# A change to a kernel

A Trainium2 kernel in raw Bass. Each change is traced through the code before it is run; then its result is given, and at the end why.

## The inputs

From the reference program:

~~~python
D_MODEL = 1024
BATCH = 1
SEQ = 1024
DEPTH = 1
DEC_BATCH = 1
DEC_SEQ = 512
PAST_LEN = 128
PLE_DIM = 256
ATTN_WIDTH = D_MODEL // 2
LRU_WIDTH = D_MODEL - ATTN_WIDTH
N_HEADS = 8
HEAD_V = ATTN_WIDTH // N_HEADS
HEAD_QK = HEAD_V // 2
ATTN_SCALE = HEAD_QK ** -0.5
Q_BLOCK = 128
N_BUCKETS = 32
MAX_DIST = 128
LRU_BLOCKS = 8
LRU_BW = LRU_WIDTH // LRU_BLOCKS
LRU_C = 8.0
CONV_W = 4
CONV_LEFT = 2
IN_COLS = 4 * ATTN_WIDTH + 2 * LRU_WIDTH
EPS = 1e-6
kernel_name = "hybrid_diffattn_rglru_encoder"
_drawn_inputs = setup_inputs
def setup_inputs(seed: int = 0) -> dict:
    key = jax.random.key(seed)
    ks = jax.random.split(key, 32)
    f32 = jnp.float32
    nrm = lambda k, s, sc: jax.random.normal(k, s, f32) * sc
    a0 = jax.random.uniform(ks[20], (DEPTH, 2, LRU_WIDTH), f32, 0.9, 0.999)
    s0 = a0 ** (1.0 / LRU_C)
    lru_lambda = jnp.log(s0) - jnp.log1p(-s0)
    return {
        "x_prompt": nrm(ks[0], (BATCH, SEQ, D_MODEL), 1.0),
        "x_sample": nrm(ks[1], (DEC_BATCH, DEC_SEQ, D_MODEL), 1.0),
        "p_prompt": nrm(ks[2], (DEPTH, BATCH, SEQ, PLE_DIM), 1.0),
        "p_sample": nrm(ks[3], (DEPTH, DEC_BATCH, DEC_SEQ, PLE_DIM), 1.0),
        "g_norm": 1.0 + nrm(ks[4], (DEPTH, D_MODEL), 0.02),
        "w_in": nrm(ks[5], (DEPTH, D_MODEL, IN_COLS), D_MODEL ** -0.5),
        "q_norm": 1.0 + nrm(ks[6], (DEPTH, HEAD_QK), 0.02),
        "k_norm": 1.0 + nrm(ks[7], (DEPTH, HEAD_QK), 0.02),
        "lam_q1": nrm(ks[8], (DEPTH, HEAD_QK), 0.1),
        "lam_k1": nrm(ks[9], (DEPTH, HEAD_QK), 0.1),
        "lam_q2": nrm(ks[10], (DEPTH, HEAD_QK), 0.1),
        "lam_k2": nrm(ks[11], (DEPTH, HEAD_QK), 0.1),
        "sub_norm": 1.0 + nrm(ks[12], (DEPTH, HEAD_V), 0.02),
        "rel_bias": nrm(ks[13], (N_BUCKETS, N_HEADS), 0.5),
        "conv_w": nrm(ks[14], (DEPTH, CONV_W, LRU_WIDTH), CONV_W ** -0.5),
        "conv_b": nrm(ks[15], (DEPTH, LRU_WIDTH), 0.01),
        "w_a": nrm(ks[16], (DEPTH, 2, LRU_BLOCKS, LRU_BW, LRU_BW), LRU_BW ** -0.5),
        "b_a": nrm(ks[17], (DEPTH, 2, LRU_WIDTH), 0.1),
        "w_x": nrm(ks[18], (DEPTH, 2, LRU_BLOCKS, LRU_BW, LRU_BW), LRU_BW ** -0.5),
        "b_x": nrm(ks[19], (DEPTH, 2, LRU_WIDTH), 0.1),
        "lru_lambda": lru_lambda,
        "w_out": nrm(ks[21], (DEPTH, ATTN_WIDTH + LRU_WIDTH, D_MODEL), (ATTN_WIDTH + LRU_WIDTH) ** -0.5),
        "w_ple": nrm(ks[22], (DEPTH, PLE_DIM, D_MODEL), PLE_DIM ** -0.5),
        "w_pg": nrm(ks[23], (DEPTH, D_MODEL, D_MODEL), D_MODEL ** -0.5),
        "g_ple": 1.0 + nrm(ks[24], (DEPTH, D_MODEL), 0.02),
    }
def setup_inputs(seed=0):
    import zlib
    import numpy as np
    out = dict(_drawn_inputs(seed))
    spreads = {}
    factors = {'g_norm': 4.446,
     'q_norm': 8.0,
     'k_norm': 8.0,
     'lam_q1': 5.955,
     'lam_k1': 8.0,
     'lam_q2': 2.747,
     'lam_k2': 4.581,
     'sub_norm': 31.708,
     'b_a': 7.87,
     'b_x': 6.099,
     'g_ple': 34.016,
     'conv_b': 5.393}
    for name, (base, spread) in spreads.items():
        noise = np.random.default_rng([zlib.crc32(name.encode()), seed]).standard_normal(out[name].shape)
        drawn = base * np.exp(spread * noise) if base else spread * noise
        out[name] = __import__('jax').numpy.asarray(drawn.astype(out[name].dtype))
    for name, factor in factors.items():
        out[name] = (out[name] * factor).astype(out[name].dtype)
    return out
~~~

## The kernel

This version passes the check below. Parts that the changes do not touch are left out, as marked.

~~~python
from contextlib import ExitStack
import numpy as np
import concourse.bass as bass
from concourse import mybir
F32 = mybir.dt.float32
F32R = mybir.dt.float32r
ALU = mybir.AluOpType
ACT = mybir.ActivationFunctionType
AX = mybir.AxisListType
ds = bass.ds
P = 128
D = 1024
KC = D // P
LONG, SHORT = 1024, 512
T = LONG + SHORT
NT = T // P
NB = T // 512
HEADS, HV, HQ = 8, 64, 32
A = HEADS * HV
W = D - A
# ... lines 21 to 27 left out
NBUCKET = 32
LINE = 2048
# ... lines 30 to 33 left out
def bias_buckets():
    rel = (LONG - 1 - np.arange(LINE)).astype(np.int64)
    half, exact = NBUCKET // 2, NBUCKET // 4
    n = np.abs(rel)
    nf = np.maximum(n, 1).astype(np.float32)
    large = exact + (np.log(nf / np.float32(exact)) / np.float32(np.log(128 / exact))
                     * np.float32(half - exact)).astype(np.int32)
    large = np.minimum(large, half - 1)
    b = np.where(rel > 0, half, 0) + np.where(n < exact, n, large)
    return (np.arange(NBUCKET)[:, None] == b[None, :]).astype(np.float32)
def encoder_layer(nc, x, p_in, g_norm, w_in, norms, lams, rel_bias, onehot, chan, w_a, w_x,
                  w_out, w_ple, w_pg, g_ple, out):
    ctx = ExitStack()
    def sem(name):
        return ctx.enter_context(nc.semaphore(name))
    def dram(name, shape, dt):
        return nc.dram_tensor(name, shape, dt, kind="Internal").ap()
    z_ch = dram("z_ch", [13 * P, T], F32)
    qk_t = dram("qk_t", [2, 2, A, T], F32)
    v_tok = dram("v_tok", [T, A], F32)
    mix_t = dram("mix_t", [2, W, T], F32)
    hpart = dram("hpart", [T, D], F32)
    o_tok = dram("o_tok", [T, A], F32)
    line_d = dram("line_d", [HEADS, LINE], F32)
    with ctx:
        def sb(name, shape, dt=F32, at=ctx):
            return at.enter_context(nc.sbuf_tensor(name, shape, dt))
        def psum(name, shape, dt=F32, at=ctx):
            return at.enter_context(nc.psum_tensor(name, shape, dt))
        ident = sb("ident", [P, P])
# ... lines 64 to 75 left out
        u_hi = sb("u_hi", [P, KC, T], F32R, phase1)
        u_lo = sb("u_lo", [P, KC, T], F32R, phase1)
        z_stage = sb("z_stage", [P, NB, 512], F32, phase1)
        sq_junk = z_stage
        wB_hi = [sb("wB_hi", [P, KC, 512], F32R, phase1)]
        alias = ExitStack()
        wB_raw = [sb("wB_raw", [P, KC, 512], F32, alias)]
        alias.close()
        wB_lo = [sb("wB_lo", [P, KC, 512], F32R, phase1)]
# ... lines 85 to 89 left out
        wA_hi = sb("wA_hi", [P, 3, KC, P], F32R, phase1)
        alias = ExitStack()
        wA_raw = sb("wA_raw", [P, 3, KC, P], F32, alias)
        alias.close()
        wA_lo = sb("wA_lo", [P, 3, KC, P], F32R, phase1)
# ... lines 95 to 97 left out
        ph1a = ExitStack()
        x_sb = sb("x_sb", [P, 4, D], F32, ph1a)
        u_tok = sb("u_tok", [P, 2, D], F32, ph1a)
        gnB = sb("gnB", [P, D], F32, ph1a)
        x_junk = sb("x_junk", [P, D], F32, ph1a)
        ssx = sb("ssx", [P, 4], F32, ph1a)
        msx = sb("msx", [P, 4], F32, ph1a)
        rsx = sb("rsx", [P, 4], F32, ph1a)
# ... lines 106 to 113 stand in the diff
        alias = ExitStack()
        wB_raw.append(sb("wK_raw", [P, KC, 512], F32, alias))
        alias.close()
        wB_lo.append(sb("wK_lo", [P, KC, 512], F32R, ph1c))
        wB_hi.append(sb("wK_hi", [P, KC, 512], F32R, ph1c))
        ph1c.close()
        wB_hi.append(wB_hi[0])
        wB_lo.append(wB_lo[0])
# ... lines 122 to 140 left out
        wa_hi = sb("wa_hi", [P, LC, D], F32R)
        early = ExitStack()
        wa_raw = sb("wa_raw", [P, LC, D], F32, early)
        early.close()
        wa_lo = sb("wa_lo", [P, LC, D], F32R)
        oT_sb = sb("oT_sb", [P, 512])
        sso = sb("sso", [P, HEADS])
        mso = sb("mso", [P, HEADS])
        rso = sb("rso", [P, HEADS])
# ... lines 150 to 174 left out
        wl_hi = sb("wl_hi", [P, LC, D], F32R, phase2)
        alias = ExitStack()
        wl_raw = sb("wl_raw", [P, LC, D], F32, alias)
        alias.close()
        wl_lo = sb("wl_lo", [P, LC, D], F32R, phase2)
# ... lines 180 to 187 left out
        wg_hi = sb("wg_hi", [P, KC, D], F32R, phase3)
        sg = sb("sg", [P, D], F32, phase3)
        e_sb = sb("e_sb", [P, D], F32, phase3)
        wp_hi = sb("wp_hi", [P, PC, D], F32R, phase3)
        early = ExitStack()
        wp_raw = sb("wp_raw", [P, PC, D], F32, early)
        early.close()
        wp_lo = sb("wp_lo", [P, PC, D], F32R, phase3)
        gpB = sb("gpB", [P, D], F32, phase3)
        p_sb = sb("p_sb", [P, PC, P], F32, phase3)
        fill1 = sb("fill1", [P, 256], F32, phase3)
        h_hi = sb("h_hi", [P, KC, P], F32R, phase3)
        h_lo = sb("h_lo", [P, KC, P], F32R, phase3)
# ... lines 201 to 203 left out
        fill2 = sb("fill2", [P, 3 * 512 + WIDE - 2 * D - 2 * PLE - A], F32, phase3)
# ... lines 205 to 208 left out
        h_sb = sb("h_sb", [P, 2, D], F32, phase3)
        hp_sb = sb("hp_sb", [P, 2, D], F32, phase3)
        x_rd = sb("x_rd", [P, D], F32, phase3)
# ... lines 212 to 216 left out
        wg_raw = sb("wg_raw", [P, KC, D], F32, early)
        early.close()
        wg_lo = sb("wg_lo", [P, KC, D], F32R, phase3)
        phase3.close()
        pp1 = ExitStack()
        uT_ps = psum("uT_ps", [P, 3, 512], F32, pp1)
        b_ps = psum("b_ps", [P, 3, 512], F32, pp1)
        qT_ps = psum("qT_ps", [P, 2, 4, P], F32, pp1)
        pp1.close()
        pp2 = ExitStack()
        s_ps = psum("s_ps", [P, 2, LONG], F32, pp2)
        w_ps = psum("w_ps", [P, LONG // P, P], F32, pp2)
        o_ps = psum("o_ps", [P, 2, 512], F32, pp2)
        pp2.close()
        pp3 = ExitStack()
        h_ps = psum("h_ps", [P, 2, 512], F32, pp3)
        t_ps = psum("t_ps", [P, KC, P], F32, pp3)
# ... lines 234 to 240 stand in the diff
        x_in = [sem(f"x_in{s}") for s in range(4)]
        x_sq = sem("x_sq"); x_ms = sem("x_ms"); x_rs = sem("x_rs"); u_done = sem("u_done")
        uT_done = sem("uT_done"); uhi_done = sem("uhi_done"); ulo_done = sem("ulo_done")
        wA_in = [sem(f"wA_in{s}") for s in range(3)]
        wAhi_done = sem("wAhi_done"); wAlo_done = sem("wAlo_done")
        z_mm = sem("z_mm"); z_sig = sem("z_sig"); z_evac = sem("z_evac"); z_out = [sem(f"z_out{s}") for s in range(NB)]
        wB_in = [sem(f"wB_in{g}") for g in range(3)]
        wBhi_done = sem("wBhi_done"); wBlo_done = [sem("wBlo_gp"), sem("wBlo_dve")]
# ... lines 249 to 295 left out
            return sum(fill_count(j) for j in range(n + 1))
        def half_out_at(n):
            blk, head, u, qt = STEPS[n]
            return u and qt == 5 if head == 0 else qt == (5 if u else 3)
        def halves_out(n):
            return sum(half_out_at(j) for j in range(n))
        IN_STEPS = 16
        WG_ORDER = [2, 3, 0, 1, 4, 5, 6, 7]
# ... lines 304 to 310 stand in the diff
        LASTM = 3 * (LC - 1) + 1
        XR = (0, 2, 5, 8)
        def z_row(m):
            return m + 1 if m == LASTM + 1 else m
        def x_columns(b):
            return slice(5 + LONG, 5 + T) if b == 0 else slice(2 + 512 * (b - 1), 2 + 512 * b)
        def staged(i):
            return sum(1 for m, b in ZB[:i] if m not in XR)
        STAGED = staged(len(ZB)) // NB
# ... lines 320 to 323 left out
        def z_stored(m):
            last = {}
            for i, zb in enumerate(ZB):
                if zb[0] == m:
                    last[staged(i) % NB] = staged(i) // NB + 1
# ... lines 329 to 332 left out
        ROWS = [slice(0, 64), slice(64, 128)]
        def unit_at(g):
            return g // UNITS_C, g // NB % 2, g % NB
        def unit_columns(b):
            at = (0, 512, YS)[b]
            return slice(at, at + 512)
        def unit_banks(g):
            if g % 2 == 0 or g >= UNITS_C * LC - NB:
                return uT_ps[:, 0, :], uT_ps[:, 1, :]
            return uT_ps[:, 2, :], qT_ps[:, 0, :, :].rearrange("p a b -> p (a b)")
        def units_to(c, e):
            return UNITS_C * c + NB * (e + 1)
# ... lines 345 to 351 stand in the diff
        STEPS = [(2 * h + u, h, u, qt) for h, u in BLOCKS for qt in range(UNITS[u][0] // P)]
        FIRST = [STEPS.index((2 * h + u, h, u, 0)) for h, u in BLOCKS]
        NSTEP = len(STEPS)
        @block.sync
        def _(sp):
            for s in range(2):
                sp.sem_inc(v_out[s], 16)
                sp.sem_inc(qh_out[s], 32)
                sp.sem_inc(fin[f"y_out{s}"], 16)
            def load_x(n):
                if n >= 4:
                    sp.wait_ge(u_done, n - 3)
                sp.dma_start(x_sb[:, n % 4, :], x[n * P:(n + 1) * P, :]).then_inc(x_in[n % 4], 16)
            def load_wA(m):
                if m >= 3:
                    sp.wait_ge(z_mm, z_blocks_to(m - 3))
                sp.dma_start(wA_raw[:, m % 3, :, :],
# ... lines 369 to 386 stand in the diff
                         ).then_inc(const_in, 16)
            load_x(8)
            load_x(9)
            load_wA(2)
            load_x(10)
            load_x(11)
            def store_z(i):
                m, b = ZB[i]
                if m in XR:
                    return
                slot = staged(i) % NB
                sp.wait_ge(z_evac, i + 1)
                sp.dma_start(z_ch[z_row(m) * P:(z_row(m) + 1) * P, b * 512:(b + 1) * 512], z_stage[:, slot, :]
                             ).then_inc(z_out[slot], 16)
# ... lines 401 to 413 left out
            def load_gate(c):
# ... lines 415 to 419 left out
                sp.dma_start(G_[:, 0:LONG], z_ch[row:row + P, TOK0:T]).then_inc(lru_g_in, 16)
                sp.dma_start(G_[:, YS:YS + SHORT], z_ch[row:row + P, 0:TOK0]).then_inc(lru_g_in, 16)
            def store_lru(c):
                row = c * P
                sp.wait_ge(lruhi_done, c + 1)
                sp.wait_ge(lrulo_done, c + 1)
                for part, tile in ((0, lru_hi), (1, lru_lo)):
                    sp.dma_start(mix_t[part, row:row + P, TOK0:T], tile[:, 0:LONG].bitcast(F32)).then_inc(lru_out, 16)
                    sp.dma_start(mix_t[part, row:row + P, 0:TOK0], tile[:, YS:YS + SHORT].bitcast(F32)
                                 ).then_inc(lru_out, 16)
            def load_wB(g, j):
                sp.dma_start(wB_raw[g][:, 2 * j:2 * j + 2, :],
                             w_in.rearrange("(k p) c -> p k c", p=P)[:, 2 * j:2 * j + 2, g * A:(g + 1) * A]
# ... lines 433 to 449 stand in the diff
                r = 9 * c + 8
                store_z(r)
                load_wA(3 * c + 5)
                if c:
                    store_lru(c - 1)
                load_gate(c)
                store_z(r + 1)
                store_z(r + 2)
                store_z(r + 3)
                if c < LC - 2:
                    load_wA(3 * c + 6)
                store_z(r + 4)
# ... lines 462 to 465 left out
                store_z(r + 5)
                swap_rows(c + 1)
                store_z(r + 6)
                if c < LC - 2:
                    load_wA(3 * c + 7)
                store_z(r + 7)
# ... lines 472 to 474 left out
                store_z(r + 8)
            store_z(35)
# ... lines 477 to 498 left out
            def load_bias(h):
                sp.dma_start(bias_at[h % 2][:], bass.AP(tensor=line_d.tensor, offset=h * LINE,
                                                        ap=[[1, P], [1, WIDE]])).then_inc(bias_in[h % 2], 16)
            def load_stack(u, h):
                n_tok, first = UNITS[u]
                for part in range(2):
                    for tile, which, at in ((q_tile(u, h % 2), 0, 2 * part), (q_tile(u, h % 2), 0, 2 * part + 1),
                                            (k_tile(u, h % 2), 1, part), (k_tile(u, h % 2), 1, 2 + part)):
                        sp.dma_start(tile[HQ * at:HQ * at + HQ, :, :].bitcast(F32),
                                     bass.AP(tensor=qk_t.tensor,
                                             offset=((2 * which + part) * A + h * HV) * T + first,
                                             ap=[[T, HQ], [HQ * T, 2], [1, n_tok]])
# ... lines 511 to 513 left out
            for t in range(NT):
                if t == 3:
# ... lines 516 to 518 left out
                    sp.wait_ge(line_out, 16)
# ... lines 520 to 574 left out
            for b in range(NB):
# ... lines 576 to 581 left out
            for n in range(NSTEP - 8):
# ... lines 583 to 585 left out
                if u == 0 and qt == 0 and head + 2 < HEADS:
                    sp.wait_ge(s_mm, 2 * (n + 4))
                    load_stack(0, head + 2)
                if u == 0 and qt == 3 and head and head % 2 == 0:
                    store_o(1, head // 2 - 1)
                    if head // 2 + 1 < HEADS // 2:
# ... lines 592 to 595 left out
                if u and qt == 4 and head + 2 < HEADS:
# ... lines 597 to 600 left out
                if u and qt == 4 and head == HEADS - 2:
                    sp.wait_ge(s_mm, 2 * (n + 4))
                    load_wg(0)
                if u and qt == 3 and head % 2 and head + 1 < HEADS:
# ... lines 605 to 634 left out
            store_o(0, HEADS // 2 - 1)
# ... lines 636 to 652 left out
            store_o(1, HEADS // 2 - 1)
# ... lines 654 to 656 left out
            sp.dma_start(gpB[:], bass.AP(tensor=g_ple.tensor, offset=0, ap=[[0, P], [1, D]])
# ... lines 658 to 660 left out
            def tail_io(n, s, i):
# ... lines 662 to 676 left out
                else:
                    for b in range(2):
                        c = slice(512 * b, 512 * b + 512)
# ... lines 680 to 686 left out
        def _(gp):
            gp.memset(ident[:], 0.0).then_inc(ident_done, 1)
            gp.memset(neghalf[:], -0.5).then_inc(ident_done, 1)
            gp.wait_ge(ident_done, 2)
            gp.affine_select(out=ident[:], in_=ident[:], compare_op=ALU.not_equal, fill=1.0, base=0,
# ... lines 692 to 697 left out
            def x_scale(n):
                rsqrt(n, ssx[:, n % 4:n % 4 + 1], msx[:, n % 4:n % 4 + 1], rsx[:, n % 4:n % 4 + 1], 1, D,
# ... lines 700 to 705 left out
                gp.wait_ge(sig_done, units_to(c, e))
                gp.wait_ge(y_done, c + 1)
                gp.tensor_tensor(gated[e][:], gated[e][:], Y[:], ALU.mult).then_inc(iy_done, 1)
            def wB_low(g, pieces):
                for j in pieces:
                    gp.wait_ge(wBhi_done, 4 * g + j + 1)
                    gp.tensor_tensor(wB_lo[g][:, 2 * j:2 * j + 2, :], wB_raw[g][:, 2 * j:2 * j + 2, :],
                                     wB_hi[g][:, 2 * j:2 * j + 2, :].bitcast(F32), ALU.subtract
# ... lines 714 to 722 stand in the diff
            steps = [0]
            def step(ins):
                steps[0] += 1
                ins.then_inc(soft_step, 1)
                gp.wait_ge(soft_step, steps[0])
            spv = [sp_w[:, j, :].rearrange("p (a b) -> p a b", b=2) for j in range(4)]
            gp.wait_ge(lam_exp, 2)
            step(gp.tensor_scalar(spv[2], spv[1], 2.0, None, ALU.add))
# ... lines 731 to 741 left out
            gp.tensor_scalar(rate[:], spv[0], LRU_C, None, ALU.mult).then_inc(soft_step, 1)
            gp.tensor_scalar(nrate[:], spv[0], -LRU_C, None, ALU.mult).then_inc(soft_step, 1)
# ... lines 744 to 767 left out
            def combine(n):
# ... lines 769 to 771 left out
                gp.tensor_tensor(two, two, ratio[:, n % 4:n % 4 + 1].to_broadcast([P, n_tok - split_at(n)]),
# ... lines 773 to 775 left out
            def wa_low(k, b):
                c = slice(512 * b, 512 * b + 512)
# ... lines 778 to 790 left out
            def o_scale(n):
                rsqrt(n, sso[:], mso[:], rso[:], HEADS, HV, fin["o_red"], fin["o_ms"], fin["o_rs"])
# ... lines 793 to 814 left out
            def tail(n, s, i):
# ... lines 816 to 821 left out
                if n == NT - 1:
                    gp.wait_ge(fin["esq"], n + 2)
                    gp.tensor_scalar(mse[:, 2:3], sse[:, 2:3], 1.0 / D, EPS, ALU.mult, ALU.add
# ... lines 825 to 827 left out
                    gp.tensor_scalar(mse[:, 3:4], sse[:, 3:4], 1.0 / D, mse[:, 2:3], ALU.mult, ALU.add
                                     ).then_inc(fin["ems"], 1)
                    gp.wait_ge(fin["ems"], n + 2)
                    gp.tensor_tensor(rse[:, s:s + 1], mse[:, 3:4], neghalf[:, 0:1], ALU.pow).then_inc(fin["ers"], 1)
                    return
                rsqrt(n, sse[:, s:s + 1], mse[:, s:s + 1], rse[:, s:s + 1], 1, D, fin["esq"], fin["ems"], fin["ers"],
                      1)
                gp.wait_ge(fin["t_done"], n + 1)
                gp.tensor_tensor(h_sb[:, s, :], h_sb[:, s, :], e_sb[:], ALU.add).then_inc(fin["y_done"], 1)
            for n in range(NT):
# ... lines 838 to 843 stand in the diff
                if n:
                    act.wait_ge(x_sq, n)
                act.activation(x_junk[:], x_sb[:, n % 4, :], ACT.Square, accum_out=ssx[:, n % 4:n % 4 + 1]
                               ).then_inc(x_sq, 1)
            def split_u(n):
                act.wait_ge(uT_done, n + 1)
                act.activation(u_hi[:, :, n * P:(n + 1) * P], uT_slot(n).rearrange("p (k t) -> p k t", t=P),
                               ACT.Copy).then_inc(uhi_done, 1)
# ... lines 852 to 856 left out
            def line_up(b):
                act.wait_ge(line_ps, b + 1)
                act.activation(line_st[:, b * 512:(b + 1) * 512], line_bank(b), ACT.Copy).then_inc(line_sb, 1)
# ... lines 860 to 873 left out
            def z_sigmoid(i):
                if ZB[i][0] in XR:
                    return
                act.wait_ge(z_mm, i + 1)
                n = staged(i)
                if n >= NB:
                    act.wait_ge(z_out[n % NB], 16 * (n // NB))
                act.activation(z_stage[:, n % NB, :], b_ps[:, i % NB, :], ACT.Sigmoid).then_inc(z_sig, 1)
            def decays(c, e):
                u = 2 * c + e
                act.wait_ge(sig_done, units_to(c, e))
                if u == 0:
# ... lines 886 to 891 stand in the diff
                act.activation(TH[:], R_[:], ACT.Tanh, scale=rate[:, c, e:e + 1]).then_inc(th_done, 1)
                act.wait_ge(a_done, u + 1)
                act.wait_ge(th_done, u + 1)
                act.activation(R_[:], A_[:], ACT.Square).then_inc(asq_done, 1)
            def root(c, e):
                act.wait_ge(m_done, 2 * c + e + 1)
                act.activation(TH[:], TH[:], ACT.Sqrt).then_inc(sqrt_done, 1)
            def wB_high(g, pieces):
                act.wait_ge(wB_in[g], 64)
# ... lines 901 to 927 stand in the diff
                act.wait_ge(lru_done, c + 1)
                act.activation(lru_hi[:], G_[:], ACT.Copy).then_inc(lruhi_done, 1)
            for c in range(LC - 1):
                r = 9 * c + 8
                g = UNITS_C * c
                sig(g)
                wA_high(3 * c + 4)
                sig(g + 1)
                if c:
                    lru_high(c - 1)
                z_sigmoid(r)
                sig(g + 2)
                z_sigmoid(r + 1)
                decays(c, 0)
                root(c, 0)
                z_sigmoid(r + 2)
# ... lines 944 to 946 left out
                z_sigmoid(r + 3)
                sig(g + 5)
                z_sigmoid(r + 4)
                decays(c, 1)
                z_sigmoid(r + 5)
# ... lines 952 to 954 left out
                z_sigmoid(r + 6)
                if c:
                    wB_high(0, (2 * c - 2, 2 * c - 1))
                z_sigmoid(r + 7)
                z_sigmoid(r + 8)
# ... lines 960 to 962 left out
            z_sigmoid(35)
            sig(UNITS_C * (LC - 1) + 2)
            def square_q(n):
# ... lines 966 to 970 left out
                act.activation(sq_junk[:, n % 2, :], b_ps[:, n % 3, :], ACT.Square).then_inc(q_sq, 1)
            def split_q(n):
                act.wait_ge(qT_done, n + 1)
                act.wait_ge(qh_out[n % 2], 32 * (n // 2) + 32)
                act.activation(qh[:, n % 2, :, :], qT_ps[:, n % 2, :, :], ACT.Copy,
                               scale=gains[:, n // NT:n // NT + 1]).then_inc(qhi_done, 1)
            for n in range(2 * NT + 2):
# ... lines 978 to 986 left out
                if n in (3, 4, 5):
                    sig(UNITS_C * LC - NB + n - 3)
# ... lines 989 to 1004 left out
            for t in range(NT):
# ... lines 1006 to 1009 left out
                act.activation(sq_junk[:, t % 2, :], b_ps[:, t % 3, :], ACT.Copy).then_inc(v_evac, 1)
# ... lines 1011 to 1067 left out
            heads_out(2 * HEADS - 1)
# ... lines 1069 to 1086 left out
            def last_halves(n):
                for b in range(2):
                    c = slice(512 * b, 512 * b + 512)
                    act.wait_ge(fin["g_mm"], n + 1 + b)
                    act.activation(sg[:, c], g_ps[:, b, :], ACT.Sigmoid).then_inc(fin["sig"], 1)
                for b in range(2):
                    c = slice(512 * b, 512 * b + 512)
# ... lines 1094 to 1119 left out
                act.wait_ge(fin["g_mm"], n + 1)
                act.activation(sg[:], g_ps[:].rearrange("p a b -> p (a b)"), ACT.Sigmoid).then_inc(fin["sig"], 1)
            for n in range(NT):
                tail(n)
        @block.vector
        def _(dve):
            links = [0]
            def link(ins):
# ... lines 1128 to 1134 stand in the diff
                    dve.wait_ge(uT_done, n - 1)
                dve.scalar_tensor_tensor(out=u_tok[:, n % 2, :], in0=x_sb[:, n % 4, :], scalar=rsx[:, n % 4:n % 4 + 1],
                                         in1=gnB[:], op0=ALU.mult, op1=ALU.mult).then_inc(u_done, 1)
            def u_low(n):
                dve.wait_ge(uhi_done, n + 1)
                dve.tensor_tensor(u_lo[:, :, n * P:(n + 1) * P], uT_slot(n).rearrange("p (k t) -> p k t", t=P),
                                  u_hi[:, :, n * P:(n + 1) * P].bitcast(F32), ALU.subtract).then_inc(ulo_done, 1)
            def z_out_of_psum(i):
                m, b = ZB[i]
                if m in XR:
                    dve.wait_ge(z_mm, i + 1)
                    if m:
                        dve.wait_ge(y_done, XR.index(m))
                    dve.tensor_copy(XP[:, x_columns(b)], b_ps[:, i % NB, :]).then_inc(z_evac, 1)
                else:
                    n = staged(i)
# ... lines 1151 to 1164 stand in the diff
            link(dve.tensor_tensor(lam_w[:, 0, :].rearrange("p (a b) -> p a b", a=2), lam_sb[:, 0:4:2, :],
                                   lam_sb[:, 1:4:2, :], ALU.mult))
            dve.tensor_reduce(lam_w[:, 1, 0:2], lam_w[:, 0, :].rearrange("p (a b) -> p a b", a=2), AX.X, ALU.add
                              ).then_inc(lam_dot, 1)
            lv = chan_sb[:, :, 9:11]
            spv = [sp_w[:, j, :].rearrange("p (a b) -> p a b", b=2) for j in range(2)]
            dve.tensor_scalar(nrate[:], lv, -1.0, 0.0, ALU.mult, ALU.max)
            link(dve.tensor_scalar(spv[1], lv, -1.0, None, ALU.mult))
            dve.tensor_tensor(spv[0], spv[1], lv, ALU.max).then_inc(lam_dot, 1)
            dve.wait_ge(lam_exp, 1)
            link(dve.tensor_tensor(lam_w[:, 1, 0:1], lam_w[:, 2, 1:2], lam_w[:, 2, 0:1], ALU.subtract))
            dve.tensor_scalar(neglam[:], lam_w[:, 1, 0:1], LAM_INIT, None, ALU.subtract)
# ... lines 1177 to 1183 stand in the diff
            dve.memset(G_[:, GAP0:GAP1], 0.0)
            dve.memset(I_[:, GAP0:GAP1], 0.0)
            dve.memset(I2_[:, GAP0:GAP1], 0.0).then_inc(lru_clear, 1)
            def conv_taps(c, taps_of):
                taps = chan_sb[:, c, :]
                for j in taps_of:
                    if j == 0:
                        dve.wait_ge(z_evac, max(i for i, zb in enumerate(ZB) if zb[0] == XR[c]) + 1)
# ... lines 1192 to 1256 left out
            for n in range(2 * NT + 2):
# ... lines 1258 to 1267 left out
                if 1 <= n <= 2 * NT:
# ... lines 1269 to 1272 left out
                    dve.tensor_tensor(qn[:, o % 2, :].rearrange("p (a b) -> p a b", b=HQ),
                                      b_ps[:, o % 3, :].rearrange("p (a b) -> p a b", b=HQ),
                                      rsq[:, o % 2, :].unsqueeze(2).to_broadcast([P, 16, HQ]),
                                      ALU.mult).then_inc(qn_done, 1)
                if n >= 2:
                    o = n - 2
                    dve.wait_ge(qhi_done, o + 1)
                    dve.scalar_tensor_tensor(out=ql[:, o % 2, :, :].rearrange("p a b -> p (a b)"),
                                             in0=qT_ps[:, o % 2, :, :].rearrange("p a b -> p (a b)"),
# ... lines 1282 to 1320 left out
            def heads_scaled(blk):
# ... lines 1322 to 1328 left out
                dve.tensor_tensor(O_at[i % 2][:, first // P:first // P + nq, HV * (head % 2):HV * (head % 2) + HV],
                                  o_ps[:, 0, 0:nq * HV].rearrange("p (t d) -> p t d", d=HV),
                                  rsum[:, at:at + nq, 0:1].to_broadcast([P, nq, HV]), ALU.mult
# ... lines 1332 to 1360 left out
            def o_normalise(n, s, i):
# ... lines 1362 to 1369 left out
                dve.tensor_tensor(O_n[:].rearrange("p (a b) -> p a b", b=HV),
                                  o_in[s][:].rearrange("p (a b) -> p a b", b=HV),
                                  rso[:].unsqueeze(2).to_broadcast([P, HEADS, HV]), ALU.mult
# ... lines 1373 to 1391 left out
            def last_halves(n, s):
                for b in range(2):
                    c = slice(512 * b, 512 * b + 512)
# ... lines 1395 to 1403 left out
                for b in range(2):
                    c = slice(512 * b, 512 * b + 512)
# ... lines 1406 to 1443 left out
            heads_scaled(2 * HEADS - 1)
# ... lines 1445 to 1454 left out
        def _(pe):
            pe.wait_ge(ident_done, 3)
            def product(dst, pairs, before=None):
                n = len(pairs)
                for k, (sh, sl, mh, ml) in enumerate(pairs):
                    if before:
                        before(k)
                    pe.matmul(dst, sh, mh, start=k == 0, stop=False)
                    pe.matmul(dst, sh, ml, start=False, stop=False)
                    mm = pe.matmul(dst, sl, mh, start=False, stop=k == n - 1)
# ... lines 1465 to 1481 stand in the diff
                pe.wait_ge(ulo_done, 4 * b + 4)
                if i >= NB:
                    pe.wait_ge(z_evac, i - NB + 1)
                c = slice(b * 512, (b + 1) * 512)
                product(b_ps[:, i % NB, :], [(wA_hi[:, m % 3, k, :], wA_lo[:, m % 3, k, :], u_hi[:, k, c], u_lo[:, k, c])
                                             for k in range(KC)], between).then_inc(z_mm, 1)
            def gate(g):
                c, e, b = unit_at(g)
                at = unit_columns(b)
                recurrence, update = unit_banks(g)
                if g < 2:
                    pe.wait_ge(line_sb, 4)
                elif g >= UNITS_C * LC - NB:
                    pe.wait_ge(sig_done, g)
                else:
                    pe.wait_ge(sig_done, g - 1)
                if g % UNITS_C == 0:
                    pe.wait_ge(y_done, c + 1)
                    pe.wait_ge(gate_w_in, 64 * c + 64)
                    pe.wait_ge(ysw_in, 32 * c + 32)
                pe.matmul(recurrence[ROWS[0], :], gate_w[ROWS[0], e, 0, :], Y[ROWS[0], at], start=True, stop=True)
                pe.matmul(update[ROWS[1], :], gate_w[ROWS[1], e, 1, :], Y[ROWS[1], at], start=True, stop=True)
                pe.matmul(recurrence[ROWS[1], :], gate_w[ROWS[0], e, 1, :], Ysw[ROWS[0], at], start=True, stop=True)
                pe.matmul(update[ROWS[0], :], gate_w[ROWS[1], e, 0, :], Ysw[ROWS[1], at], start=True, stop=True
                          ).then_inc(gate_mm, 1)
            for n in range(4):
# ... lines 1508 to 1520 stand in the diff
                gates = {0: (0, 1), 1: (2,), 3: (3, 4), 4: (5,)}
                for i in range(9):
                    for g in gates.get(i, ()):
                        gate(UNITS_C * c + g)
                    z_block(r + i)
            gate(UNITS_C * (LC - 1))
            gate(UNITS_C * (LC - 1) + 1)
            z_block(35)
            gate(UNITS_C * (LC - 1) + 2)
            def qkv_tile(n):
                g, t = n // NT, n % NT
                c = slice(t * P, (t + 1) * P)
# ... lines 1533 to 1537 left out
                if n < NB:
                    pe.wait_ge(z_evac, 36)
                elif n < 2 * NT + NB:
                    pe.wait_ge(qn_done, n - NB + 1)
                else:
                    pe.wait_ge(v_evac, 2 + n - 2 * NT - NB + 1)
                dst = b_ps[:, n % NB, :]
                for k in range(KC):
                    pe.matmul(dst, u_hi[:, k, c], wB_hi[g][:, k, :], start=k == 0, stop=False)
                    pe.matmul(dst, u_hi[:, k, c], wB_lo[g][:, k, :], start=False, stop=False)
                    mm = pe.matmul(dst, u_lo[:, k, c], wB_hi[g][:, k, :], start=False, stop=k == KC - 1)
                mm.then_inc(qkv_mm, 1)
            def scores(n, c):
# ... lines 1551 to 1556 left out
                for b in range(UNITS[u][0] // 512):
                    mm = pe.matmul(s_ps[:, c, b * 512:(b + 1) * 512], q_tile(u, hh)[:, c, qt * P:(qt + 1) * P],
                                   k_tile(u, hh)[:, c, b * 512:(b + 1) * 512], start=True, stop=True)
                mm.then_inc(s_mm, 1)
            for n in range(3 * NT):
# ... lines 1562 to 1567 left out
                if n == 2:
                    gate(UNITS_C * LC - 3)
                    pe.wait_ge(sig_done, UNITS_C * LC - NB - 1)
                if n in (4, 5):
                    gate(UNITS_C * LC - 6 + n)
                if 2 <= n < 2 * NT + 2:
# ... lines 1574 to 1577 left out
                    for c in range(4):
                        mm = pe.transpose(qT_ps[:, o % 2, c, :], qn[:, o % 2, c * P:(c + 1) * P], ident[:])
                    mm.then_inc(qT_done, 1)
            def turn(n):
# ... lines 1582 to 1585 left out
                for k in range(UNITS[STEPS[n][2]][0] // P):
                    mm = pe.transpose(w_ps[:, k, :], weights_at(n)[:, 0, k * P:(k + 1) * P], ident[:])
                mm.then_inc(wT_done, 1)
            def values(n, part=None):
# ... lines 1590 to 1600 left out
                for k in ks:
                    for j in range(2):
                        mm = pe.matmul(o_ps[HV * j:HV * j + HV, 0, pair * P:(pair + 1) * P],
                                       V_at[i % 2][:, first // P + k, HV * (head % 2):HV * (head % 2) + HV],
                                       WT[:, (n + j) % 4, k, :], start=k == 0, stop=k == nq - 1)
                if part != 0:
                    mm.then_inc(o_mm, 1)
            def heads_back(blk):
                pe.wait_ge(oT_done, blk + 1)
                for pair in range(UNITS[blk % 2][0] // P // 2):
                    mm = pe.transpose(o_ps[:, 0, pair * P:(pair + 1) * P], oT_sb[:, pair * P:(pair + 1) * P],
                                      ident[:])
                mm.then_inc(o_tr, 1)
            def half_product(f):
                j, k = f // 4, f % 4
                t, c = j // 2, slice(j % 2 * 512, (j % 2 + 1) * 512)
# ... lines 1617 to 1630 left out
                mm = pe.matmul(dst, lo, wl_hi[:, k, c], start=False, stop=k == 3)
                if k == 3:
                    mm.then_inc(f_mm, 1)
# ... lines 1634 to 1652 left out
            def turn_o(n):
                pe.wait_ge(fin["o_norm"], 2 + n + 1)
                for c in range(LC):
                    mm = pe.transpose(t_ps[:, c, :], O_n[:, c * P:(c + 1) * P], ident[:])
                mm.then_inc(fin["o_tr"], 1)
            def mix_product(n, between=None):
                pe.wait_ge(fin["m_lo"], 1 + n + 1)
                pe.wait_ge(fin["h_done"], 1 + n)
                for b in range(2):
                    c = slice(b * 512, (b + 1) * 512)
                    mm = product(h_ps[:, b, :], [(m_hi[:, k, :], m_lo[:, k, :], wa_hi[:, k, c], wa_lo[:, k, c])
# ... lines 1664 to 1666 left out
                mm.then_inc(fin["h_mm"], 1)
            def turn_h(n, s):
# ... lines 1669 to 1672 left out
                for k in range(KC):
                    mm = pe.transpose(t_ps[:, k, :], h_sb[:, s, k * P:(k + 1) * P], ident[:])
                mm.then_inc(fin["h_tr"], 1)
            def tail(n, s):
# ... lines 1677 to 1689 left out
                def gate_product():
                    for j in range(2):
                        pe.wait_ge(wg_lo_done[j], KC // 2)
                    pe.wait_ge(fin["h_lo"], 1 + n + 1)
                    pe.wait_ge(fin["sig"], n + 1)
                    for b in range(2):
                        if n == 0 and b:
                            pe.wait_ge(hp_done, 2 * NT - 1)
                        c = slice(b * 512, (b + 1) * 512)
                        mm = product(g_ps[:, b, :], [(h_hi[:, k, :], h_lo[:, k, :], wg_hi[:, k, c], wg_lo[:, k, c])
                                                     for k in range(KC)])
                        if n == NT - 1 or b == 1:
                            mm.then_inc(fin["g_mm"], 1)
                def embedding_product():
# ... lines 1704 to 1708 left out
                    for b in range(2):
                        c = slice(b * 512, (b + 1) * 512)
                        mm = product(e_ps[:, b, :], [(p_hi[:, k, :], p_lo[:, k, :], wp_hi[:, k, c], wp_lo[:, k, c])
                                                     for k in range(PC)])
                        if n == NT - 1 or b == 1:
                            mm.then_inc(fin["e_mm"], 1)
# ... lines 1715 to 1729 left out
            heads_back(2 * HEADS - 1)
# ... lines 1731 to 1736 left out
def kernel(**inputs):
# ... lines 1738 to 1741 left out
                         np.tile(g["sub_norm"][0], P // HV), np.tile(g["sub_norm"][0], P // HV)], axis=1)
    by_channel = np.concatenate([g["conv_w"][0], g["conv_b"], g["b_a"][0], g["b_x"][0], g["lru_lambda"][0]], axis=0)
    def block(first, c):
        return np.arange(first + c * P, first + (c + 1) * P)
    columns = [np.arange(3 * A), block(4 * A, 0)]
    for c in range(LC):
        columns += [block(5 * A, c)] + ([block(4 * A, c + 1)] if c < LC - 1 else []) + [block(3 * A, c)]
    columns = np.concatenate(columns)
# ... lines 1750 to 1761 stand in the diff
        "w_out": g["w_out"][0],
        "w_ple": g["w_ple"][0],
        "w_pg": g["w_pg"][0],
        "g_ple": g["g_ple"][0],
    }
    nc = bacc.Bacc("TRN2", target_bir_lowering=False, num_devices=1, dynamic_dma_scratch_size=1024)
    feed, args = {}, []
    for name, a in arrays_in.items():
# ... lines 1770 to 1772 left out
    out = nc.dram_tensor("out_y", (T, D), F32, kind="ExternalOutput").ap()
# ... lines 1774 to 1776 left out
~~~

## The check

Each version is built for the chip and then run in the instruction-level simulator with its race detector on. The run must end, and the outputs must be finite and agree with the reference within bounds. A version can fail by a data race, a semaphore race, a deadlock, NaN or inf, wrong values, a read of memory that it has not written, or a refusal by the build. The simulator fills memory that was never written with NaN and refuses most reads of bytes that still belong to an earlier tile.

## Change 1, to the kernel above

~~~diff
--- before.py
+++ after.py
@@ -106,8 +106,9 @@
         lam_sb = sb("lam_sb", [P, 4, HQ], F32, ph1a)
         lam_w = sb("lam_w", [P, 3, 2 * HQ], F32, ph1a)
         sp_w = sb("sp_w", [P, 4, 2 * LC], F32, ph1a)
-        rb_sb = sb("rb_sb", [NBUCKET, HEADS], F32, ph1a)
-        oh_sb = sb("oh_sb", [NBUCKET, LINE], F32, ph1a)
+        g_col = sb("g_col", [P, KC], F32, ph1a)
+        rb_sb = sb("rb_sb", [P, HEADS], F32, ph1a)
+        oh_sb = sb("oh_sb", [P, 512], F32, ph1a)
         line_st = sb("line_st", [HEADS, LINE], F32, ph1a)
         ph1a.close()
         ph1c = ExitStack()
@@ -234,7 +235,7 @@
         g_ps = psum("g_ps", [P, 2, 512], F32, pp3)
         e_ps = psum("e_ps", [P, 2, 512], F32, pp3)
         pp3.close()
-        const_in = sem("const_in"); gnB_in = sem("gnB_in"); soft_step = sem("soft_step")
+        const_in = sem("const_in"); gnB_in = sem("gnB_in"); gn_turned = sem("gn_turned"); soft_step = sem("soft_step")
         ident_done = sem("ident_done"); chain = sem("chain")
         line_ps = sem("line_ps"); line_sb = sem("line_sb"); line_out = sem("line_out")
         lam_exp = sem("lam_exp"); lam_dot = sem("lam_dot");
@@ -304,7 +305,9 @@
         def half_bank(j):
             return o_ps[:, 1, :] if j < IN_STEPS or j % 2 else g_ps[:, 1, :]
         def uT_slot(n):
-            return (uT_ps[:, 0:2, :].rearrange("p a b -> p (a b)") if n % 2 == 0 else
+            if n == 2:
+                return b_ps[:, 1:3, :].rearrange("p a b -> p (a b)")
+            return (uT_ps[:, 0:2, :].rearrange("p a b -> p (a b)") if n == 0 or n % 2 and n > 1 else
                     qT_ps[:].rearrange("p a b c -> p (a b c)"))
         ZB = [(0, 0), (1, 0), (0, 1), (1, 1), (0, 2), (2, 0), (1, 2), (2, 1), (2, 2)]
         ZB += [(m, b) for m in range(3, 3 * LC) for b in range(NB)]
@@ -345,7 +348,7 @@
         gated = [I_, I2_]
         SOFT_STEPS = 25
         def line_bank(b):
-            return uT_ps[0:HEADS, 2, :]
+            return uT_ps[0:HEADS, b, :] if b < NB else qT_ps[0:HEADS, 0, :, :].rearrange("p a b -> p (a b)")
         UNITS = {0: (SHORT, 0), 1: (LONG, SHORT)}
         TOK0 = SHORT
         BLOCKS = [(h, u) for h in range(HEADS) for u in range(2)]
@@ -369,18 +372,18 @@
                              w_in.rearrange("(k p) c -> p k c", p=P)[:, :, 3 * A + m * P:3 * A + (m + 1) * P]
                              ).then_inc(wA_in[m % 3], 16)
             load_x(0)
-            sp.dma_start(gnB[:], bass.AP(tensor=g_norm.tensor, offset=0, ap=[[0, P], [1, D]])).then_inc(gnB_in, 16)
             load_x(1)
             load_x(2)
             load_x(3)
             load_wA(0)
             load_x(4)
-            sp.dma_start(rb_sb[:], rel_bias).then_inc(const_in, 16)
-            sp.dma_start(oh_sb[:], onehot).then_inc(const_in, 16)
             load_x(5)
             load_wA(1)
             load_x(6)
             load_x(7)
+            sp.dma_start(oh_sb[:], onehot).then_inc(const_in, 16)
+            for b in range(4):
+                sp.dma_start(rb_sb[NBUCKET * b:NBUCKET * b + NBUCKET, :], rel_bias).then_inc(const_in, 16)
             sp.dma_start(chan_sb[:], chan).then_inc(const_in, 16)
             sp.dma_start(norm_sb[:], norms).then_inc(const_in, 16)
             sp.dma_start(lam_sb[:], bass.AP(tensor=lams.tensor, offset=0, ap=[[0, P], [HQ, 4], [1, HQ]])
@@ -433,17 +436,16 @@
                              ).then_inc(wB_in[g], 16)
             store_z(0)
             store_z(1)
-            sp.wait_ge(line_sb, 4)
-            sp.dma_start(line_d, line_st[:]).then_inc(line_out, 16)
             store_z(2)
             store_z(3)
             load_wA(3)
             store_z(4)
             sp.wait_ge(lru_clear, 1)
             load_gate_w(0)
+            sp.wait_ge(line_sb, 4)
+            sp.dma_start(line_d, line_st[:]).then_inc(line_out, 16)
             swap_rows(0)
-            for i in range(5, 7):
-                store_z(i)
+            store_z(6)
             load_wA(4)
             store_z(7)
             for c in range(LC - 1):
@@ -714,9 +716,9 @@
                                      ).then_inc(wBlo_done[0], 1)
             for n in range(NT):
                 x_scale(n)
-                if n == 4:
+                if n == 3:
                     wA_low(0)
-                if n == 6:
+                if n == 5:
                     wA_low(1)
                 if n == 11:
                     wA_low(2)
@@ -838,6 +840,7 @@
                 tail(n, n % 2, n // 2)
         @block.scalar
         def _(act):
+            act.dma_start(g_col[:], g_norm).then_inc(gnB_in, 16)
             act.sem_inc(v_evac, 2)
             def square_x(n):
                 act.wait_ge(x_in[n % 4], 16 * (n // 4) + 16)
@@ -886,6 +889,8 @@
                     act.wait_ge(soft_step, SOFT_STEPS)
                 if u:
                     act.wait_ge(scan_done, u)
+                else:
+                    act.wait_ge(line_out, 16)
                 act.activation(A_[:], R_[:], ACT.Exp, scale=nrate[:, c, e:e + 1]).then_inc(a_done, 1)
                 if c and e == 0:
                     act.wait_ge(sum_done, c)
@@ -901,27 +906,26 @@
                 for j in pieces:
                     act.activation(wB_hi[g][:, 2 * j:2 * j + 2, :], wB_raw[g][:, 2 * j:2 * j + 2, :], ACT.Copy
                                    ).then_inc(wBhi_done, 1)
-            for n in range(3):
+            for n in range(4):
                 square_x(n)
             for n in range(NT):
                 split_u(n)
-                if n + 3 < NT:
-                    square_x(n + 3)
                 if n == 1:
                     wA_high(0)
                 if n == 3:
                     wA_high(1)
+                if 1 <= n < NT - 3:
+                    square_x(n + 3)
+                if n == 7:
+                    z_sigmoid(1)
                 if n == 8:
                     wA_high(2)
-                if n in (6, 8, 10):
-                    line_up((n - 6) // 2)
-                if n == 7:
-                    z_sigmoid(1)
-            line_up(3)
             z_sigmoid(3)
             act.wait_ge(lam_dot, 2)
             act.activation(lam_w[:, 2, 0:2], lam_w[:, 1, 0:2], ACT.Exp).then_inc(lam_exp, 1)
             act.activation(sp_w[:, 1, :], sp_w[:, 0, :], ACT.Exp, scale=-1.0).then_inc(lam_exp, 1)
+            for b in range(4):
+                line_up(b)
             wA_high(3)
             z_sigmoid(6)
             def lru_high(c):
@@ -1128,7 +1132,10 @@
                 links[0] += 1
                 ins.then_inc(chain, 1)
                 dve.wait_ge(chain, links[0])
-            dve.wait_ge(gnB_in, 16)
+            dve.wait_ge(gn_turned, 1)
+            dve.tensor_copy(gnB[:], uT_slot(1)).then_inc(chain, 1)
+            links[0] += 1
+            dve.wait_ge(chain, links[0])
             def normalise(n):
                 dve.wait_ge(x_rs, n + 1)
                 if n >= 2:
@@ -1151,14 +1158,22 @@
                     dve.wait_ge(z_sig, z_sigs(i))
                     dve.tensor_tensor(z_stage[:, n % NB, :], z_stage[:, n % NB, :], b_ps[:, i % NB, :], ALU.mult
                                       ).then_inc(z_evac, 1)
-            normalise(0)
-            for n in range(NT):
-                if n + 1 < NT:
-                    normalise(n + 1)
+            for n in range(3):
+                normalise(n)
+            u_low(0)
+            normalise(3)
+            u_low(1)
+            u_low(2)
+            u_low(3)
+            normalise(4)
+            normalise(5)
+            for n in range(4, NT):
+                if n + 2 < NT:
+                    normalise(n + 2)
                 u_low(n)
                 if n in (5, 7, 9):
                     z_out_of_psum((n - 5) // 2)
-            dve.wait_ge(const_in, 80)
+            dve.wait_ge(const_in, 128)
             dve.tensor_scalar(gains[:, 0:1], norm_sb[:, 0:1], ATTN_SCALE, None, ALU.mult)
             dve.tensor_copy(gains[:, 1:2], norm_sb[:, 1:2])
             dve.tensor_scalar(gains[:, 2:3], norm_sb[:, 2:3], 1.0 - LAM_INIT, None, ALU.mult)
@@ -1177,7 +1192,6 @@
             z_out_of_psum(3)
             dve.wait_ge(uT_done, NT)
             dve.wait_ge(x_sq, NT)
-            dve.wait_ge(line_out, 16)
             for a, b in ((0, 2), (2 + LONG, 5 + LONG), (XPAD - 1, XPAD)):
                 dve.memset(XP[:, a:b], 0.0)
             dve.memset(R_[:, GAP0:GAP1], 0.0)
@@ -1465,17 +1479,17 @@
                 return mm
             def transpose_u(n):
                 pe.wait_ge(u_done, n + 1)
-                if n >= 2:
-                    pe.wait_ge(ulo_done, n - 1)
+                if n >= 3:
+                    pe.wait_ge(ulo_done, n - 1 if n > 4 else n - 2)
                 for k in range(KC):
                     mm = pe.transpose(uT_slot(n)[:, k * P:(k + 1) * P], u_tok[:, n % 2, k * P:(k + 1) * P], ident[:])
                 mm.then_inc(uT_done, 1)
-            def line(b):
-                pe.wait_ge(const_in, 80)
-                if b:
-                    pe.wait_ge(line_sb, b)
-                pe.matmul(line_bank(b), rb_sb[:], oh_sb[:, b * 512:(b + 1) * 512], start=True, stop=True
-                          ).then_inc(line_ps, 1)
+            def lines():
+                pe.wait_ge(const_in, 128)
+                for b in range(4):
+                    rows = slice(NBUCKET * b, NBUCKET * b + NBUCKET)
+                    pe.matmul(line_bank(b), rb_sb[rows, :], oh_sb[rows, :], start=True, stop=True
+                              ).then_inc(line_ps, 1)
             def z_block(i, between=None):
                 m, b = ZB[i]
                 pe.wait_ge(wAlo_done, m + 1)
@@ -1508,13 +1522,14 @@
                 transpose_u(n)
             for i in range(4):
                 def more_tokens(k):
-                    if k == 1:
+                    if k == (1 if i else 3):
                         transpose_u(4 + 2 * i)
-                    if k == 5:
+                    if k == (5 if i else 6):
                         transpose_u(5 + 2 * i)
                 z_block(i, more_tokens)
-                line(i)
-            for i in range(4, 8):
+            z_block(4)
+            lines()
+            for i in range(5, 8):
                 z_block(i)
             for c in range(LC - 1):
                 r = 9 * c + 8
@@ -1750,12 +1765,12 @@
     arrays_in = {
         "x": np.concatenate([g["x_sample"][0], g["x_prompt"][0]], axis=0),
         "p_in": np.concatenate([g["p_sample"][0, 0], g["p_prompt"][0, 0]], axis=0).T,
-        "g_norm": g["g_norm"][0],
+        "g_norm": g["g_norm"][0].reshape(KC, P).T,
         "w_in": g["w_in"][0][:, columns],
         "norms": per_part,
         "lams": np.stack([g["lam_q1"][0], g["lam_k1"][0], g["lam_q2"][0], g["lam_k2"][0]]),
         "rel_bias": g["rel_bias"],
-        "onehot": bias_buckets(),
+        "onehot": bias_buckets().reshape(NBUCKET, 4, 512).transpose(1, 0, 2).reshape(P, 512),
         "chan": by_channel.reshape(11, LC, P).transpose(2, 1, 0),
         "w_a": g["w_a"][0],
         "w_x": g["w_x"][0],
~~~

### Trace

1. The hunks in order.
- SBUF: new `g_col` [P, KC]; `rb_sb` becomes [P, HEADS]; `oh_sb` becomes [P, 512].
- Semaphores: new `gn_turned`.
- PSUM: `uT_slot` sends n = 2 to `b_ps[:, 1:3, :]` and swaps the parity of later tiles; `line_bank(b)` uses uT banks 0, 1, 2 and the first qT bank.
- sync: the broadcast load of `gnB` goes away; `oh_sb` and four `rb_sb` loads move later; the `line_d` store moves behind `load_gate_w(0)`; `store_z(5)` goes.
- gpsimd: `wA_low(0)` and `wA_low(1)` move one tile earlier.
- scalar: loads `g_col` into `gnB_in`; `decays` waits `line_out`; four squares run ahead; `line_up` is grouped.
- vector: waits `gn_turned`, copies `uT_slot(1)` into `gnB`; tile order changes; the constants wait is 128; the `line_out` wait goes.
- tensor: the `transpose_u` wait changes; `lines()` replaces `line(b)`; the call points move.
- host: `g_norm` and `onehot` are relaid.

2. SBUF operands. `oh_sb` falls from 2048 × 4 = 8192 bytes a partition to 2048. `g_col` adds 8 × 4 = 32 bytes. `rb_sb` keeps 32 bytes a partition. The pool gets smaller. `g_norm` reshaped to (8, 128) and turned is [128, 8], which matches `g_col`. `onehot` becomes 4 × 32 = 128 rows of 512, matching `oh_sb`, and row block b holds columns 512b to 512b+511. Shapes agree.

3. Constant counts. `oh_sb` gives 16, `rb_sb` 4 × 16 = 64, and `chan`, `norms`, `lams` give 48. The total is 128, as both waits now ask. Only the full total is awaited, so completion order among these DMAs does not matter.

4. PSUM slots. Does a transpose overwrite a tile still being read? n = 0 uses uT, 1 uses qT, 2 uses b_ps banks 1 and 2, 3 uses uT, 4 uses qT, 5 uses uT, 11 uses uT. For n = 3 the wait is `ulo_done` ≥ 1, which frees tile 0. For n = 4 it is 2, which frees tile 1. For n = 5 it is 4, which frees tile 3, and for n = 11 it is 10, which frees tile 9. `u_low` itself waits for `uhi_done`, so the scalar read is finished too. Tile 2 has banks 1 and 2; `z_block(1)` writes bank 1 after `ulo_done` ≥ 4, which includes tile 2. The slots are ordered.

5. Tile order. The vector engine runs `normalise` 0, 1, 2, then `u_low(0)`, `normalise(3)` (needs `uT_done` 2), `u_low` 1, 2, 3, then `normalise` 4 and 5 (need `uT_done` 3 and 4). At n = 4, `normalise(6)` needs `uT_done` 5, that is tile 4 inside `z_block(0)`, which itself needs `ulo_done` 4, already given. Squares cover 0 to 3 ahead and n + 3 for n = 1 to 8, that is 4 to 11. No cycle appears in this order, provided `normalise(0)` can begin.

6. The bias lines. `lines()` follows `z_block(4)`, whose b = 2 demands `ulo_done` ≥ 12, so every u tile has been read out of uT and qT. The four products read rows 0, 32, 64, 96, the starts that the Trainium skill's tensor engine page names for row tiles. That skill's PSUM page warns against different row tiles writing one bank at once; here the four outputs are in four different banks. The first gates wait `line_sb` ≥ 4, which covers reuse of those banks. This closes.

7. The moved store of `line_d`. It waits `line_sb` 4 after `load_gate_w(0)`, which follows `lru_clear`. `lru_clear` comes from the vector memsets, which no longer wait `line_out`, so that side does not circle. The overlay of `line_st` with the later tiles depends on lines left out; the new wait before the first `A_` write suggests that a tile written after it is the one concerned. `ZB[5]` is (2, 0) and 2 is in `XR`, so the dropped `store_z(5)` was an empty call.

8. The gain `gnB`. Previously `sp.dma_start(gnB[:], ...).then_inc(gnB_in, 16)` filled it by a partition broadcast. Now the scalar queue loads `g_col[:]` and increments `gnB_in` by 16, and the vector block starts with `dve.wait_ge(gn_turned, 1)` followed by `dve.tensor_copy(gnB[:], uT_slot(1))`. `uT_slot(1)` is the whole of `qT_ps`, two banks, 1024 fp32 values. Who spreads the column gains over the partitions and writes them there?

9. Looking for that writer on the tensor engine: the printed block starts with `pe.wait_ge(ident_done, 3)` and `def product`. The edited parts are `transpose_u`, `lines`, and the call loop. `transpose_u(n)` waits `u_done` ≥ n + 1 and increments `uT_done`. `lines` increments `line_ps`. Nothing in any added line reads `g_col`, waits on `gnB_in`, or increments `gn_turned`.

10. Could the increment sit in a line left out? `gn_turned` is created by this diff, so an unchanged line cannot name it. Could a whole hunk be absent from view? The hunk offsets say otherwise: after the vector hunk at 1177 the shift is +14; the next hunk is 1465 to 1479, also +14; its length is 17 in both; then 1508 to 1522 is again +14, growing by one, and 1750 to 1765 is +15. On the earlier side, 838 to 840 is +2, 886 to 889 is +3, 901 to 906 is +5, and 1128 to 1132 is +4 after the net loss of one line. No added instruction is hidden between them.

11. Other sources of the increment, in the printed lines: the sync block makes `sem_inc` calls only on `v_out`, `qh_out` and `y_out`; the scalar block adds one on `v_evac`. The copy into `gnB` increments `chain`, and comes after the wait. So `gn_turned` stays at 0 on every schedule.

12. Following the stop. The vector queue blocks on its first instruction. `normalise(0)` never runs, so `u_done` stays 0. The tensor engine's `transpose_u(0)` waits `u_done` ≥ 1. The scalar engine finishes squares 0 to 3 and then `split_u(0)` waits `uT_done` ≥ 1. Sync finishes loads 0 to 3 and weight 0, then `load_x(4)` waits `u_done` ≥ 1. GpSimd does `x_scale` 0 to 3, then waits for high weight parts that the scalar engine would make after `split_u(1)`. All five are stuck.

13. Is anything met sooner? The early work writes `x_sb` slots 0 to 3 once each, `g_col` once, and `x_junk` in turn under `x_sq`. The never-written `qT_ps` would be read by the gain copy, but the wait stands in front of it. Nothing in the shapes points to a build refusal. The forecast is therefore a hang at the vector engine's first wait, certain on every schedule and ahead of any numerical result.

Verdict before the run: it deadlocks (chance of passing: 2 in 100).

### Result

The version deadlocked.

~~~text
DeadlockException: Deadlock detected!
simulate(): machine quiescent with 56 timeline(s) still parked — deadlock:
  core 0 I-1691: parked on SemWait { wait: SyncWait { sync_type: semaphore, id: 119, ant_name: Some("uT_done"), wait_mode: sem_ge_imm, wait_value: Some(1), wait_reg: None }, receive_overhead_ns: 8 }
  core 0 I-3213: parked on SemWait { wait: SyncWait { sync_type: semaphore, id: 102, ant_name: Some("gn_turned"), wait_mode: sem_ge_imm, wait_value: Some(1), wait_reg: None }, receive_overhead_ns: 7 }
  core 0 I-5262: parked on SemWait { wait: SyncWait { sync_type: semaphore, id: 118, ant_name: Some("u_done"), wait_mode: sem_ge_imm, wait_value: Some(1), wait_reg: None }, receive_overhead_ns: 29 }
[cut]
~~~

## Trying a fix

Steps 8 to 12 found this fault. I-3213, parked on `gn_turned` for 1, is the vector wait before the `gnB` copy. I-1691, on `uT_done` for 1, fits `split_u(0)`; I-5262, on `u_done` for 1, fits `transpose_u(0)` or `load_x(4)`. The rest is cut.

~~~diff
--- before.py
+++ after.py
@@ -1519,4 +1519,8 @@
                 pe.matmul(update[ROWS[0], :], gate_w[ROWS[1], e, 0, :], Ysw[ROWS[1], at], start=True, stop=True
                           ).then_inc(gate_mm, 1)
+            pe.wait_ge(gnB_in, 16)
+            for k in range(KC):
+                mm = pe.transpose(uT_slot(1)[:, k * P:(k + 1) * P], g_col[:, k:k + 1].to_broadcast([P, P]), ident[:])
+            mm.then_inc(gn_turned, 1)
             for n in range(4):
                 transpose_u(n)
~~~

Each of the eight transposes sees column k repeated 128 times, so every partition receives `g_norm[128k + j]`; the last raises `gn_turned` to 1. `ident_done` and `gnB_in` order the inputs. `transpose_u(1)` reuses the banks only after `u_done` 2, hence after the copy. The risks are whether the build accepts a zero-step transpose input, and a race over `line_st` in left-out aliases after the moved `line_out` wait. The later tile order, as recounted in step 5, closes, so passing is likely. Chance of passing: 84 in 100.

The patched version passed the check.

The run confirms that the added writer and increment let the kernel finish with right values; the patched version was not run on a chip. The patch cures the fault and keeps the gain's new route. It gives up no part of the change; the transposes only wait for data they read. The forecast's race over `line_st` rested on left-out aliases, and the run reported none. No hunk was tested alone.

## Why change 1 failed

The rule comes from the code: a wait for 1 on a semaphore that nothing increments cannot end. Before the change, `gnB_in` protected these lines: the broadcast load both filled `gnB` and raised the count that the vector queue awaited. A bare increment of `gn_turned` would have left the gain copy reading unwritten PSUM. The Trainium skill's page on debugging hangs lists unsatisfiable semaphore waits as a cause of hangs, so a chip would hang too.

The trace in hindsight. The forecast was right, by the right cause. Steps 8 to 11 decided it: the gain's consumer was found, then its missing writer and missing increment. The hunk offsets of step 10 exclude only a hidden net gain or loss of lines, not a replacement of equal length; for that it is the printed diff that shows no increment. Step 12's account of GpSimd rests on the body of `wA_low`, which is left out. Step 7 guessed that `line_st` lies under a tile written after the new `line_out` wait; the patched version keeps the same store and the same wait, so the overlay raises nothing in the simulator. That pass likewise raises nothing against the tile slots, the bias lines, and the order examined in steps 4 to 6. The trace named no second fault, and the run showed none.

To carry over. When a change replaces a DMA-filled buffer with one built on chip through a new semaphore, find the instruction that writes the source and the one that increments that semaphore, and follow what happens if either is absent: a missing increment stalls the wait, and a missing writer leaves the reader with data that was never written.
